# A change to a kernel

A Trainium2 kernel in raw Bass. Each change is traced through the code before it is run; then its result is given, and at the end why.

## The inputs

From the reference program:

~~~python
D_MODEL = 1024
BATCH = 1
SEQ = 128
DEPTH = 1
DEC_BATCH = 1
DEC_SEQ = 1024
PAST_LEN = 128
GRID_W = 64
CHUNK = 128
EPS = 1e-6
SSD_HEADS = 8
SSD_HEADDIM = 64
SSD_WIDTH = SSD_HEADS * SSD_HEADDIM
SSD_GROUPS = 2
SSD_STATE = 128
SSD_CONV = 5
XBC_DIM = SSD_WIDTH + 2 * SSD_GROUPS * SSD_STATE
RET_HEADS = 8
RET_KDIM = 64
RET_VDIM = 64
RET_QK_WIDTH = RET_HEADS * RET_KDIM
RET_V_WIDTH = RET_HEADS * RET_VDIM
ROPE_BASE = 10000.0
MIX_WIDTH = SSD_WIDTH + RET_V_WIDTH
PROJ_WIDTH = SSD_WIDTH + XBC_DIM + 2 * SSD_HEADS + 2 * RET_QK_WIDTH + 2 * RET_V_WIDTH
PEER_HEADS = 8
PEER_NKEYS = 128
PEER_EXPERTS = PEER_NKEYS * PEER_NKEYS
PEER_QDIM = 256
PEER_HALF = PEER_QDIM // 2
PEER_TOPK = 16
PEER_BLOCK = 128
kernel_name = 'hybrid_ssd_retention_peer_diffusion_step'
~~~

The reference program's inputs, by name, type and shape:

~~~text
x_prompt: float32 [1, 128, 1024]
x_sample: float32 [1, 1024, 1024]
state_ssd_fwd: float32 [1, 1, 8, 64, 128]
state_ssd_bwd: float32 [1, 1, 8, 64, 128]
state_ret_fwd: float32 [1, 1, 8, 64, 64]
state_ret_bwd: float32 [1, 1, 8, 64, 64]
c: float32 [1, 1024]
c_ctx: float32 [1024]
w_mod: float32 [1, 1024, 6144]
b_mod: float32 [1, 6144]
ln1_w: float32 [1, 1024]
w_in: float32 [1, 1024, 3600]
conv_w: float32 [1, 5, 1024]
conv_b: float32 [1, 1024]
dt_bias_f: float32 [1, 8]
dt_bias_b: float32 [1, 8]
a_log_f: float32 [1, 8]
a_log_b: float32 [1, 8]
d_skip: float32 [1, 8]
ssm_norm_w: float32 [1, 512]
ret_logit_f: float32 [1, 8]
ret_logit_b: float32 [1, 8]
ret_gn_w: float32 [1, 512]
ret_gn_b: float32 [1, 512]
w_out: float32 [1, 1024, 1024]
ln2_w: float32 [1, 1024]
peer_wq: float32 [1, 1024, 2048]
peer_keys: float32 [1, 8, 2, 128, 128]
peer_u: float32 [1, 16384, 1024]
peer_v: float32 [1, 16384, 1024]
lnf_w: float32 [1024]
~~~

## The kernel

This version passes the check below. Parts that the changes do not touch are left out, as marked.

~~~python
from contextlib import ExitStack
import numpy as np
import concourse.bass as bass
from concourse import mybir
F32 = mybir.dt.float32
F32R = mybir.dt.float32r
U32 = mybir.dt.uint32
ALU = mybir.AluOpType
ACT = mybir.ActivationFunctionType
AXX = mybir.AxisListType.X
UPTO = 99
P = 128
D = 1024
KD = D // P
NT = 9
T = NT * P
HEADS = 8
HD = 64
W_ = HEADS * HD
# ... lines 20 to 30 left out
class Chain:
    def __init__(self, eng, sem):
        self.eng, self.sem, self.base, self.n, self.per = eng, sem, 0, 0, None
# ... lines 34 to 40 left out
        self.base, self.n = n * self.per, 0
    def link(self, ins):
        ins.then_inc(self.sem, 1)
        self.n += 1
        self.eng.wait_ge(self.sem, self.base + self.n)
# ... lines 46 to 50 left out
def clear_sems(nc, sems):
    nums = sorted(s.num for s in sems)
    with nc.Block() as block:
        @block.gpsimd
        def _(pool):
            first = nums[0]
            for a, b in zip(nums, nums[1:] + [None]):
                if b != a + 1:
                    pool.sem_clear(range(first, a + 1))
                    first = b
def bcast_rows(row, n=P):
    return bass.AP(tensor=row.tensor, offset=row.offset, ap=[[0, n]] + list(row.ap)[-1:])
def modulation(nc, g):
    GW = 512
    NG = 6 * D // GW
    with ExitStack() as ctx:
        sb = lambda n, s, d=F32: ctx.enter_context(nc.sbuf_tensor(n, s, d))
# ... lines 68 to 117 left out
        def _(dve):
# ... lines 119 to 121 left out
            with dve.Fori(0, NG // 3) as i:
                for s in range(3):
                    dve.wait_ge(group_done, i * 3 + s + 1)
                    cols = bass.ds(i * (3 * GW) + s * GW, GW)
                    dve.tensor_tensor(row[:, cols], g.ps[s][0:2, :], bm[:, cols], ALU.add).then_inc(row_done, 1)
            dve.wait_ge(cols_done, 1)
            m = g.ps[3][:, 0:4 * KD * 2].rearrange("p (v k s) -> p v k s", v=4, k=KD)
            for v in range(2):
                own.link(dve.tensor_copy(g.shift[:, v], m[:, 2 * v]))
                own.link(dve.scalar_tensor_tensor(g.gain[:, v], m[:, 2 * v + 1], 1.0, lnc[:, v], ALU.add, ALU.mult))
def norm_transpose(nc, g, v):
    with ExitStack() as ctx:
        sb = lambda n, s, d=F32: ctx.enter_context(nc.sbuf_tensor(n, s, d))
        sems = []
        sem = lambda n: new_sem(nc, ctx, f"nt{v}_{n}", sems)
        xn = [sb(f"xn{v}{i}", [P, D]) for i in range(2)]
        junk = sb(f"ntjunk{v}", [P, D])
        ss, rs = sb(f"ntss{v}", [P, NT]), sb(f"ntrs{v}", [P, NT])
        chain_sem, ms_ready, root_done, rstd_ready = sem("chain"), sem("ms"), sem("root"), sem("rstd")
# ... lines 141 to 156 left out
        def _(act):
            act.sem_inc(banks_free_a, 2)
            act.wait_ge(ms_ready, 1)
            act.activation(rs[:], ss[:], ACT.Sqrt).then_inc(root_done, 1)
            def body(t, s, seq):
                act.wait_ge(turned, t + 1)
                for k in range(H):
                    a = act.activation(g.hT[:, k, bass.ds(t * P, P)], g.ps[4 * s + k // 4][:, (k % 4) * P:(k % 4 + 1) * P],
                                       ACT.Identity, bias=g.shift[:, v, k, seq:seq + 1], scale=g.gain[:, v, k, seq:seq + 1])
# ... lines 166 to 168 left out
        def _(dve):
# ... lines 170 to 173 left out
            for t in range(NT):
                own.link(dve.tensor_tensor_reduce(junk[:], g.X[:, t, :], g.X[:, t, :], 1.0, 0.0, ALU.mult, ALU.add,
                                                  ss[:, t:t + 1]))
            own.link(dve.tensor_scalar(ss[:], ss[:], 1.0 / D, EPS, ALU.mult, ALU.add))
            dve.sem_inc(ms_ready, 1)
            dve.wait_ge(root_done, 1)
# ... lines 180 to 183 left out
            def evac(t, s, seq):
                dve.wait_ge(turned, t + 1)
                for k in range(H, KD):
                    a = dve.tensor_scalar(g.hT[:, k, bass.ds(t * P, P)], g.ps[4 * s + k // 4][:, (k % 4) * P:(k % 4 + 1) * P],
                                          g.gain[:, v, k, seq:seq + 1], g.shift[:, v, k, seq:seq + 1], ALU.mult, ALU.add)
# ... lines 189 to 201 left out
        def _(pe):
            pe.sem_inc(xn_free, 2)
            def body(t, s, seq):
# ... lines 205 to 214 left out
def project_in(nc, g):
    PAD = TAPS // 2
    WID = T + 4 * PAD
    LAT = P + 2 * PAD
    TG = 384
    NB = XBC // P
    NQ = 3
    with ExitStack() as ctx:
        sb = lambda n, s, d=F32: ctx.enter_context(nc.sbuf_tensor(n, s, d))
# ... lines 224 to 228 left out
        cv = [sb(f"cv{i}", [P, T]) for i in range(2)]
# ... lines 230 to 233 left out
        small, wd_loaded, padded, chain_sem, chain_sem_v = sem("small"), sem("wd"), sem("padded"), sem("chain"), sem("chainv")
# ... lines 235 to 292 left out
        def _(pe):
            with pe.Fori(0, NB // 2) as i:
                for s in range(2):
                    pe.wait_ge(wx_loaded[s], i * 16 + 16)
                    pe.wait_ge(banks_free, i * 2 + s + 1)
                    for q in range(T // TG):
                        for k in range(KD):
                            mm = pe.matmul(g.ps[3 * s + q][:, 0:TG], wx[s][:, k, :], g.hT[:, k, q * TG:(q + 1) * TG],
# ... lines 301 to 303 left out
            for t in range(NT):
                for k in range(KD):
                    mm = pe.matmul(g.ps[6][:, 16 * t:16 * t + 16], g.hT[:, k, t * P:(t + 1) * P], wd[:, k, :],
# ... lines 307 to 309 left out
            def group(grp, s):
                pe.wait_ge(wt_loaded[s], (grp // 2) * 16 + 16)
                for t in range(NT):
                    if not (isinstance(grp, int) and t < NQ):
                        pe.wait_ge(tile_copied, grp * NT + (t - NQ + 1))
                    for k in range(KD):
                        mm = pe.matmul(g.ps[t % NQ][:], g.hT[:, k, t * P:(t + 1) * P], wt[s][:, k, :],
# ... lines 317 to 322 left out
        def _(act):
# ... lines 324 to 326 left out
            def copy_in(n, s, i):
# ... lines 328 to 331 left out
                for q in range(1, T // TG):
# ... lines 333 to 336 left out
            def silu(n, s, i):
# ... lines 338 to 340 left out
                act.activation(cv[s][:, P:T], acc[s][:, LAT:LAT + T - P], ACT.Silu, bias=cb[:, bass.ds(n, 1)]).then_inc(chain_sem, 1)
# ... lines 342 to 357 left out
        def _(dve):
# ... lines 359 to 361 left out
            with dve.Fori(0, NB // 2) as i:
                for s in range(2):
# ... lines 364 to 367 left out
                    for tap in range(TAPS):
# ... lines 369 to 372 left out
                        else:
                            z = dve.scalar_tensor_tensor(acc[s][:], x, w, acc[s][:], ALU.mult, ALU.add)
# ... lines 375 to 379 left out
RSC = HD ** -0.5
def decay_terms(nc, g):
    with ExitStack() as ctx:
        sb = lambda n, s, d=F32: ctx.enter_context(nc.sbuf_tensor(n, s, d))
# ... lines 384 to 392 left out
        chain = sem("chain")
# ... lines 394 to 402 left out
        def _(act):
# ... lines 404 to 410 left out
            act.activation(g.EC[:], cum[:], ACT.Exp).then_inc(exps_done, 1)
            act.activation(g.WD[:], c[:], ACT.Exp).then_inc(exps_done, 1)
            act.activation(g.CD[:], g.ps[2][:, 0:16 * NR].rearrange("p (r c) -> p r c", r=NR), ACT.Exp).then_inc(exps_done, 1)
# ... lines 414 to 424 left out
        def _(dve):
            own = Chain(dve, chain)
            dve.wait_ge(loaded, 7 * 16)
            own.link(dve.tensor_tensor(x[:, 0:NT], x[:, 0:NT], bias[:].unsqueeze(1).broadcast_to([P, NT, 16]), ALU.add))
# ... lines 429 to 432 left out
            own.link(dve.tensor_scalar(w[:], u[:], 1.0, None, ALU.add))
# ... lines 434 to 441 left out
            own.link(dve.tensor_tensor(c[:], c[:], m[:], ALU.add))
            own.link(dve.scalar_tensor_tensor(g.DT[:], x[:], 0.0, c[:], ALU.max, ALU.add))
# ... lines 444 to 458 left out
            own.link(dve.tensor_tensor(ef[:], ef[:], eb[:], ALU.add))
# ... lines 460 to 476 left out
def segment(pe, g, q, bank, r):
    mm = pe.matmul(bank[:], g.ident[:], g.mneg[:, q // 2], start=True, stop=False, skip_group_check=True)
    for h in range(4):
        mm = pe.matmul(bank[:, h * P:(h + 1) * P], g.sel[:, 4 * q + h, :], g.cumT[:, bass.ds(r * P, P)],
                       start=False, stop=(h == 3), skip_group_check=True)
    return mm
def heads_bcast(ap):
    return ap.unsqueeze(2).broadcast_to([ap.shape[0], HEADS, HD])
REC = W_ + 2 * P + 2 * W_
def backward_states(nc, g):
    with ExitStack() as ctx:
        sb = lambda n, s, d=F32: ctx.enter_context(nc.sbuf_tensor(n, s, d))
# ... lines 489 to 492 left out
        rec = [sb(f"bwrec{i}", [P, REC]) for i in range(2)]
        rt, rp = sb("bwrt", [P, 2 * W_]), sb("bwrp", [P, 2 * W_])
        rope = sb("rope", [P, NT, 96])
        xw, vw = sb("bwxw", [P, W_]), sb("bwvw", [P, W_])
        tmp, tmpr = sb("bwtmp", [P, W_]), sb("bwtmpr", [HD, W_])
        small, zeroed, loaded = sem("small"), sem("zeroed"), [sem("ld0"), sem("ld1")]
        turned, x_copied, k_ready, xw_ready, vw_ready, states_done, state_ready = (
            sem(n) for n in ("turned", "xcopied", "k", "xw", "vw", "states", "state"))
        rec_stored, out_stored, chain = [sem("rec0"), sem("rec1")], sem("out"), sem("chain")
# ... lines 502 to 510 left out
        def _(sp):
            sp.dma_start(rope[:], g.rope_d.rearrange("(t p) c -> p t c", p=P)).then_inc(small, 16)
            sp.dma_start(g.SB[:, NT, :], g.ssd_bwd_T).then_inc(small, 16)
            sp.dma_start(g.SBr[:, NT, :], g.ret_bwd_T).then_inc(small, 16)
            sp.sem_inc(rec_stored[0], 16)
            sp.sem_inc(rec_stored[1], 16)
            sp.sem_inc(state_ready, 2)
            def load(n, s, t, a, b):
                sp.wait_ge(state_ready, n + 1)
# ... lines 520 to 524 left out
        def _(act):
            def copy(n, s, t, a, b):
                act.wait_ge(turned, n + 1)
                act.wait_ge(rec_stored[s], ((n // 2) * 16 + 16))
                act.activation(rec[s][:, 0:W_], g.ps[0][:], ACT.Copy)
                act.activation(rec[s][:, W_:W_ + 2 * P], g.ps[1][:, 0:2 * P], ACT.Copy).then_inc(x_copied, 1)
                act.wait_ge(x_copied, n + 1)
                act.wait_ge(k_ready, n + 1)
                act.dma_start(g.rec_d[bass.ds(t * P, P), :], rec[s][:]).then_inc(rec_stored[s], 16)
                if isinstance(n, int):
                    act.wait_ge(state_ready, n + 3)
                    act.dma_start(g.ssd_b_out, g.SB[:, b, :]).then_inc(out_stored, 16)
                    act.dma_start(g.ret_b_out, g.SBr[:, b, :]).then_inc(out_stored, 16)
            steps(act, copy)
            act.wait_ge(out_stored, 32)
# ... lines 540 to 542 left out
        def _(pool):
            pool.memset(g.SB[:, 0, :], 0.0).then_inc(zeroed, 1)
            pool.memset(g.SBr[:, 0, :], 0.0).then_inc(zeroed, 1)
            def weigh(n, s, t, a, b):
                pool.wait_ge(loaded[s], (n // 2) * 32 + 32)
                pool.wait_ge(state_ready, n + 2)
                pool.tensor_tensor(vw[:].rearrange("p (h d) -> p h d", h=HEADS), tk[s][:, 2 * W_:].rearrange("p (h d) -> p h d", h=HEADS),
                                   heads_bcast(g.WD[:, NT, 8:16]), ALU.mult).then_inc(vw_ready, 1)
            steps(pool, weigh)
        @block.vector
        def _(dve):
            own = Chain(dve, chain)
            dve.wait_ge(small, 48)
            dve.wait_ge(zeroed, 2)
            def step(n, s, t, a, b):
# ... lines 558 to 563 left out
                dve.tensor_tensor(rp[:].rearrange("p (h c) -> p h c", c=HD), qk.rearrange("p (h c) -> p h c", c=HD),
                                  rope[:, bass.ds(t, 1), 0:64].broadcast_to([P, 16, HD]), ALU.mult)
                own.link(dve.tensor_tensor(v4(rt[:], 0), v4(qk, 1), sin, ALU.mult))
                own.link(dve.tensor_tensor(v4(rt[:], 1), v4(qk, 0), sin, ALU.mult))
                out = rec[s][:, W_ + 2 * P:REC]
                own.link(dve.tensor_tensor(v4(out, 0), v4(rp[:], 0), v4(rt[:], 0), ALU.subtract))
                own.link(dve.tensor_tensor(v4(out, 1), v4(rp[:], 1), v4(rt[:], 1), ALU.add))
                dve.sem_inc(k_ready, 1)
                dve.wait_ge(x_copied, n + 1)
                dve.tensor_tensor(xw[:].rearrange("p (h d) -> p h d", h=HEADS), rec[s][:, 0:W_].rearrange("p (h d) -> p h d", h=HEADS),
                                  g.WD[:, bass.ds(t, 1), 8:16].rearrange("p o h -> p (o h)").unsqueeze(2).broadcast_to([P, HEADS, HD]),
                                  ALU.mult).then_inc(xw_ready, 1)
                own.link(dve.tensor_tensor(tmp[:].rearrange("p (h d) -> p h d", h=HEADS),
                                           g.SB[:, bass.ds(a, 1), :].rearrange("p o (h d) -> p (o h) d", h=HEADS),
                                           g.CD[:, bass.ds(t, 1), 8:16].rearrange("p o h -> p (o h)").unsqueeze(2).broadcast_to([P, HEADS, HD]),
                                           ALU.mult))
                own.link(dve.tensor_tensor(tmpr[:].rearrange("p (h d) -> p h d", h=HEADS),
                                           g.SBr[:, bass.ds(a, 1), :].rearrange("p o (h d) -> p (o h) d", h=HEADS),
                                           heads_bcast(g.CD[0:HD, NT, 8:16]), ALU.mult))
                dve.wait_ge(states_done, n + 1)
                if not isinstance(n, int):
                    dve.wait_ge(out_stored, 32)
                own.link(dve.tensor_tensor(g.SB[:, bass.ds(b, 1), :].rearrange("p o c -> p (o c)"), tmp[:], g.ps[2][:], ALU.add))
                own.link(dve.tensor_tensor(g.SBr[:, bass.ds(b, 1), :].rearrange("p o c -> p (o c)"), tmpr[:], g.ps[3][0:HD, :], ALU.add))
                dve.sem_inc(state_ready, 1)
            steps(dve, step)
        @block.tensor
        def _(pe):
            def step(n, s, t, a, b):
                pe.wait_ge(loaded[s], (n // 2) * 32 + 32)
                pe.wait_ge(state_ready, n + 2)
# ... lines 595 to 598 left out
                for gr in range(2):
                    pe.matmul(g.ps[2][:, gr * 256:(gr + 1) * 256], rec[s][:, W_ + gr * P:W_ + (gr + 1) * P],
                              xw[:, gr * 256:(gr + 1) * 256], start=True, stop=True)
                pe.wait_ge(vw_ready, n + 1)
                pe.wait_ge(k_ready, n + 1)
                for h in range(HEADS):
                    k = rec[s][:, W_ + 2 * P + W_ + h * HD:][:, 0:HD]
                    mm = pe.matmul(g.ps[3][0:HD, h * HD:(h + 1) * HD], k, vw[:, h * HD:(h + 1) * HD], start=True, stop=True)
                mm.then_inc(states_done, 1)
            steps(pe, step)
def forward_scan(nc, g):
    with ExitStack() as ctx:
        sb = lambda n, s, d=F32: ctx.enter_context(nc.sbuf_tensor(n, s, d))
        sems = []
        sem = lambda n: new_sem(nc, ctx, f"fw_{n}", sems)
        zvg = [sb(f"zvg{i}", [P, 3 * W_]) for i in range(2)]
        bc = [sb(f"bc{i}", [P, 4, P]) for i in range(2)]
        rec = [sb(f"fwrec{i}", [P, REC]) for i in range(2)]
        qkT = sb("qkT", [HD, 16, P])
# ... lines 618 to 625 stand in the diff
        ycat, yT = sb("ycat", [P, 2 * W_]), sb("yT", [P, KD, P])
        st = sb("fwst", [P, 9])
# ... lines 628 to 641 stand in the diff
        block = ctx.enter_context(nc.Block())
        def steps(eng, body):
            body(0, 0, 0, 0)
            with eng.Fori(0, (NT - 1) // 2) as i:
                body(i * 2 + 1, 1, 1, i * 2 + 2)
                body(i * 2 + 2, 0, 1, i * 2 + 3)
        @block.sync
        def _(sp):
            for dst, src in ((skip[:], bcast_rows(g.skip_row)), (nw[:], bcast_rows(g.ssm_w)), (gw[:], bcast_rows(g.gn_w)),
                             (gb[:], bcast_rows(g.gn_b)), (g1[:, 0], bcast_rows(g.mod_d[0, 2 * D:3 * D])),
                             (g1[:, 1], bcast_rows(g.mod_d[1, 2 * D:3 * D])), (wo, g.w_out.rearrange("(k p) n -> p k n", p=P))):
                sp.dma_start(dst, src).then_inc(small, 16)
            sp.sem_inc(mixed, 2)
            sp.sem_inc(x_stored[0], 16)
            sp.sem_inc(x_stored[1], 16)
            def load(n, s, seq, b):
                sp.wait_ge(mixed, n + 1)
                sp.wait_ge(x_stored[s], (n // 2) * 16 + 16)
                rows = bass.ds(n * P, P)
                for dst, src in ((zvg[s][:, 0:W_], g.tok_d[rows, 0:W_]), (zvg[s][:, W_:], g.tok_d[rows, 3 * W_:5 * W_]),
                                 (bc[s][:], g.xbc_d[4 * P:, :].rearrange("(c p) t -> p c t", p=P)[:, :, rows]),
                                 (rec[s][:], g.rec_d[rows, :]), (xt[s][:], g.x_all[rows, :])):
                    sp.dma_start(dst, src).then_inc(loaded[s], 16)
# ... lines 665 to 674 stand in the diff
        @block.gpsimd
        def _(pool):
            pool.wait_ge(small, 7 * 16)
# ... lines 678 to 692 stand in the diff
            def step(n, s, seq, b):
                act.wait_ge(loaded[s], (n // 2) * 80 + 80)
                act.wait_ge(qkT_done, n + 1)
                if not isinstance(n, int):
                    act.wait_ge(new_states, n)
                for q in range(4):
                    z = act.activation(qkT[:, 4 * q:4 * q + 4, :].rearrange("p h t -> p (h t)"), g.ps[q][0:HD, :], ACT.Copy)
                    z.then_inc(qkT_ready, 1)
                if not isinstance(n, int):
                    act.wait_ge(M_ready, n)
                for q in range(4):
                    act.wait_ge(seg_done, n * 4 + q + 1)
                    for h in range(4):
                        c = 4 * q + h
                        z = act.activation(dec[:, c, :], g.ps[(5, 6, 7, 0)[q]][:, h * P:(h + 1) * P], ACT.Exp,
                                           bias=g.NC[:, bass.ds(n, 1), c])
                    z.then_inc(dec_ready, 1)
                if not isinstance(n, int):
# ... lines 711 to 732 stand in the diff
            def link(ins):
                ins.then_inc(chain, 1)
                own.n += 1
                dve.wait_ge(chain, own.base + own.n + PRE)
            def step(n, s, seq, b):
                own.step(n)
                dve.wait_ge(loaded[s], (n // 2) * 80 + 80)
                dve.wait_ge(dec_ready, n * 4 + 2)
                link(dve.tensor_tensor(dec[:, 0:8, :], dec[:, 0:8, :], row8(g.DT, n, 0).unsqueeze(2).broadcast_to([P, HEADS, P]), ALU.mult))
                dve.wait_ge(d1_ready, n + 1)
                link(dve.tensor_tensor(dec[:, 0:8, :], dec[:, 0:8, :], dec[:, 8:16, :], ALU.add))
                dve.wait_ge(st_done, n + 1)
                for gr in range(2):
                    z = dve.tensor_tensor(M[:, 4 * gr:4 * gr + 4, :], dec[:, 4 * gr:4 * gr + 4, :],
                                          g.ps[4][:, gr * P:(gr + 1) * P].unsqueeze(1).broadcast_to([P, 4, P]), ALU.mult)
                    link(z)
                dve.sem_inc(M_ready, 1)
                dve.wait_ge(sr_done, n + 1)
                for q in range(2):
# ... lines 752 to 773 stand in the diff
                link(dve.tensor_tensor(h8(r[:]), h8(r[:]), heads_bcast(mean[:]), ALU.subtract))
                link(dve.tensor_tensor(r2[:], r[:], r[:], ALU.mult))
                link(dve.tensor_reduce(st[:, 1:9], h8(r2[:]), AXX, ALU.add))
                link(dve.tensor_scalar(st[:, 1:9], st[:, 1:9], 1.0 / HD, EPS, ALU.mult, ALU.add))
                dve.sem_inc(ms_ready, 1)
                dve.wait_ge(new_states, n + 1)
# ... lines 780 to 788 stand in the diff
                dve.scalar_tensor_tensor(ycat[:, 0:W_], y[:], st[:, 0:1], nw[:], ALU.mult, ALU.mult)
                link(dve.tensor_tensor(h8(r[:]), h8(r[:]), heads_bcast(st[:, 1:9]), ALU.mult))
                link(dve.tensor_tensor(r[:], r[:], gw[:], ALU.mult))
# ... lines 792 to 810 stand in the diff
            def step(n, s, seq, b):
                first = isinstance(n, int)
# ... lines 813 to 819 stand in the diff
                mm.then_inc(st_done, 1)
                for c in range(16):
# ... lines 822 to 835 stand in the diff
                pe.wait_ge(zeroed, 1)
                for gr in range(2):
                    c = bc[s][:, 2 + gr, :]
                    cols = slice(gr * 256, (gr + 1) * 256)
# ... lines 840 to 859 stand in the diff
                for h in range(HEADS):
                    cols = slice(h * HD, (h + 1) * HD)
# ... lines 862 to 867 stand in the diff
                mm.then_inc(yT_done, 1)
                pe.wait_ge(yT_ready, n + 1)
                for q in range(2):
                    for k in range(KD):
# ... lines 872 to 877 stand in the diff
        sb = lambda n, s, d=F32: ctx.enter_context(nc.sbuf_tensor(n, s, d))
        sems = []
        sem = lambda n: new_sem(nc, ctx, f"es_{n}", sems)
        wq = [sb(f"wq{i}", [P, KD, P]) for i in range(2)]
        qT = [sb(f"qT{i}", [P, T]) for i in range(2)]
        keys = sb("keys", [P, NH, NKEY])
        small, w_loaded, hT_stored = sem("small"), [sem("w0"), sem("w1")], sem("hst")
        q_done, qT_ready, s_done, s_copied = sem("q"), sem("qT"), sem("s"), sem("sc")
# ... lines 886 to 891 left out
        def _(sp):
# ... lines 893 to 895 left out
            sp.dma_start(g.h2T_d, g.hT[:]).then_inc(hT_stored, 16)
# ... lines 897 to 902 left out
        def _(pe):
            def query(n, s, i):
                pe.wait_ge(w_loaded[s], i * 16 + 16)
                for b in range(T // TG):
                    for k in range(KD):
                        mm = pe.matmul(g.ps[3 * s + b][:, 0:TG], wq[s][:, k, :], g.hT[:, k, b * TG:(b + 1) * TG],
                                       start=(k == 0), stop=(k == KD - 1))
                mm.then_inc(q_done, 1)
            def score(n, s):
                pe.wait_ge(qT_ready, n + 1)
                for j, (a, b) in enumerate(PARTS):
                    bank = bank_of(s, j)
                    pe.wait_ge(s_copied, n * 3 + j + 1)
                    for t in range(a, b):
                        mm = pe.matmul(g.ps[bank][:, (t - a) * P:(t - a + 1) * P], qT[s][:, t * P:(t + 1) * P],
# ... lines 918 to 929 left out
        def _(act):
            with act.Fori(0, NH // 2) as i:
                for s in range(2):
                    n = i * 2 + s
                    act.wait_ge(q_done, n + 1)
                    for b in range(T // TG):
# ... lines 936 to 938 left out
        def _(dve):
            dve.sem_inc(s_copied, 2)
            with dve.Fori(0, NH // 2) as i:
                for s in range(2):
                    n = i * 2 + s
                    for j, (a, b) in enumerate(PARTS):
# ... lines 945 to 947 left out
def select_experts(nc, g):
    NH = 2 * HEADS
    with ExitStack() as ctx:
        sb = lambda n, s, d=F32: ctx.enter_context(nc.sbuf_tensor(n, s, d))
# ... lines 952 to 963 left out
        small, copied, top_ready, exp_ready, ab_ready, hit_ready, out_ready, turned, done, chain, pchain = (
            sem(n) for n in ("small", "copied", "top", "exp", "ab", "hit", "out", "turned", "done", "chain", "pchain"))
# ... lines 966 to 980 left out
        def _(act):
            act.sem_inc(done, 1)
            def copy(n, s):
                if not isinstance(n, int):
# ... lines 985 to 994 left out
        def _(pool):
            pool.wait_ge(small, 16)
            def tile(n, s):
                pool.wait_ge(ab_ready, n + 1)
                if not isinstance(n, int):
# ... lines 1000 to 1002 left out
                pool.tensor_tensor(ppad[:], iota16[:, 0:1], iota16[:, 0:1], ALU.add)
# ... lines 1004 to 1011 left out
        def _(dve):
            own = Chain(dve, chain)
            link = own.link
            dve.wait_ge(small, 16)
            def tile(n, s):
# ... lines 1017 to 1036 left out
                link(dve.tensor_tensor(cand[:], b4[:, :, 0, :].unsqueeze(3).broadcast_to([P, HEADS, TOPK, TOPK]),
                                       b4[:, :, 1, :].unsqueeze(2).broadcast_to([P, HEADS, TOPK, TOPK]), ALU.add))
                rounds(lambda i: cand[:, i].rearrange("p a b -> p (a b)"), lambda i: top[:, i, :], lambda i: pos[:, i, :], HEADS)
                if not isinstance(n, int):
# ... lines 1041 to 1052 left out
                link(dve.tensor_reduce(out3[:, 1], hit[1][:], AXX, ALU.add))
                dve.wait_ge(exp_ready, n + 1)
                link(dve.tensor_reduce(den[:], o, AXX, ALU.add))
# ... lines 1056 to 1058 left out
                link(dve.tensor_reduce(out3[:, 0], hit[0][:], AXX, ALU.add))
# ... lines 1060 to 1070 left out
def dense_gates(nc, g):
    G, B = 8, 2
    RT = P // G
    with ExitStack() as ctx:
        sb = lambda n, s, d=F32: ctx.enter_context(nc.sbuf_tensor(n, s, d))
# ... lines 1076 to 1079 left out
        out = [sb(f"gates{i}", [P, NKEY, P]) for i in range(2)]
# ... lines 1081 to 1089 left out
        def hot(eng, ready, makes):
            eng.wait_ge(small, 16)
            with eng.Fori(0, T // (2 * G)) as i:
# ... lines 1093 to 1117 left out
        def _(pe):
            with pe.Fori(0, T // (2 * G)) as i:
# ... lines 1120 to 1129 left out
        def _(act):
            act.sem_inc(copied, 2 * B)
            def tile(t, s):
                act.wait_ge(stored[s], (t // 2) * 16 + 16)
                with act.Fori(0, RT // 2) as i:
                    for h in range(2):
                        for b in range(B):
                            act.wait_ge(prod, t * (RT * B) + i * (2 * B) + (h * B + b + 1 + 2 * B))
                            first = i * (2 * G) + (h * G + b * (G // B))
                            act.activation(out[s][:, :, bass.ds(first, G // B)].rearrange("p c t -> p t c"),
                                           g.ps[2 * h + b][:].rearrange("p (t c) -> p t c", c=P), ACT.Copy).then_inc(copied, 1)
            tiles(act, tile)
def experts(nc, g):
    TG, NE = 384, NKEY
    NB = T // TG
    with ExitStack() as ctx:
        sb = lambda n, s, d=F32: ctx.enter_context(nc.sbuf_tensor(n, s, d))
# ... lines 1147 to 1149 left out
        h_hi, h_lo = sb("h_hi", [P, KD, T], F32R), sb("h_lo", [P, KD, T], F32R)
        uw, u_hi, u_lo = pair("uw", [P, KD, P]), pair("u_hi", [P, KD, P], F32R), pair("u_lo", [P, KD, P], F32R)
        vw, v_hi, v_lo = pair("vw", [P, D]), pair("v_hi", [P, D], F32R), pair("v_lo", [P, D], F32R)
        gt, a, a_hi, a_lo = pair("gt", [P, T]), pair("ga", [P, T]), pair("a_hi", [P, T], F32R), pair("a_lo", [P, T], F32R)
# ... lines 1154 to 1156 left out
        (h_hi_ready, h_lo_ready, u_hi_ready, u_lo_ready, v_hi_ready, v_lo_ready, s_done, act_done, a_ready, a_hi_ready,
         a_lo_ready, y_done, y_added, zeroed) = (
# ... lines 1159 to 1164 left out
        def load_v(sp, e, s):
            sp.dma_start(vw[s][:], g.peer_v[:, bass.ds(e, 1), :].rearrange("p o d -> p (o d)")).then_inc(v_loaded[s], 16)
# ... lines 1167 to 1196 left out
        def _(act):
# ... lines 1198 to 1203 left out
            def block_(j, s, last=False):
                e = j * 2 + s
                act.wait_ge(s_done, e + 1)
                if not isinstance(j, int):
# ... lines 1208 to 1213 left out
                if not isinstance(j, int) or j > 0:
# ... lines 1215 to 1217 left out
                act.activation(v_hi[s][:], vw[s][:], ACT.Copy).then_inc(v_hi_ready, 1)
# ... lines 1219 to 1228 left out
        def _(pool):
# ... lines 1230 to 1234 left out
            def low(j, s, last=False):
# ... lines 1236 to 1239 left out
                pool.tensor_tensor(v_lo[s][:], vw[s][:], f(v_hi[s][:]), ALU.subtract).then_inc(v_lo_ready, 1)
# ... lines 1241 to 1246 left out
        def _(dve):
            dve.memset(g.Y[:], 0.0).then_inc(zeroed, 1)
# ... lines 1249 to 1252 left out
            dve.wait_ge(zeroed, 1)
# ... lines 1254 to 1261 left out
            def add(j):
                for m in range(YP):
                    dve.wait_ge(y_done, j * YP + m + 1)
                    y = g.Y[:, m // 2, (m % 2) * 512:(m % 2 + 1) * 512]
                    dve.tensor_tensor(y, y, g.ps[6 + m % 2][:], ALU.add).then_inc(y_added, 1)
# ... lines 1267 to 1269 left out
            with dve.Fori(1, NE // 2) as j:
                gate(j, 0)
                dve.wait_ge(y_added, j * YP - YP + 2)
                add(j - 1)
# ... lines 1274 to 1277 left out
            add(NE // 2 - 1)
        @block.tensor
        def _(pe):
            def hidden(j, s):
# ... lines 1282 to 1284 left out
                if not isinstance(j, int):
                    pe.wait_ge(act_done, e - 1)
                for b in range(NB):
                    cols = slice(b * TG, (b + 1) * TG)
                    for k in range(KD):
                        for i, (u, h) in enumerate(((u_hi, h_hi), (u_hi, h_lo), (u_lo, h_hi))):
                            mm = pe.matmul(g.ps[3 * s + b][:, 0:TG], u[s][:, k, :], h[:, k, cols],
                                           start=(k == 0 and i == 0), stop=(k == KD - 1 and i == 2))
                mm.then_inc(s_done, 1)
            def output(j):
                pe.wait_ge(a_lo_ready, j * 2 + 2)
                pe.wait_ge(v_lo_ready, j * 2 + 2)
                for m in range(YP):
                    pe.wait_ge(y_added, j * YP + m + 1)
                    rows, cols = slice((m // 2) * P, (m // 2 + 1) * P), slice((m % 2) * 512, (m % 2 + 1) * 512)
                    for s in range(2):
                        for i, (x, v) in enumerate(((a_hi, v_hi), (a_hi, v_lo), (a_lo, v_hi))):
                            mm = pe.matmul(g.ps[6 + m % 2][:], x[s][:, rows], v[s][:, cols],
# ... lines 1303 to 1312 left out
def final_norm(nc, g):
    with ExitStack() as ctx:
        sb = lambda n, s, d=F32: ctx.enter_context(nc.sbuf_tensor(n, s, d))
        sems = []
        sem = lambda n: new_sem(nc, ctx, f"fn_{n}", sems)
        x = sb("fnx", [P, NT, D])
        g2, lnf, junk = sb("g2", [P, 2, D]), sb("lnfw", [P, D]), sb("fnjunk", [P, D])
        ss = sb("fnss", [P, NT])
        small, loaded, chain, ms_ready, root_done, stored = (sem(n) for n in ("small", "ld", "chain", "ms", "root", "st"))
# ... lines 1322 to 1324 left out
        def _(sp):
            for dst, src in ((g2[:, 0], bcast_rows(g.mod_d[0, 5 * D:6 * D])), (g2[:, 1], bcast_rows(g.mod_d[1, 5 * D:6 * D])),
                             (lnf[:], bcast_rows(g.lnf)), (x[:], g.x1_d.rearrange("(t p) d -> p t d", p=P))):
                sp.dma_start(dst, src).then_inc(small, 16)
            with sp.Fori(0, NT) as t:
                sp.wait_ge(chain, t + (3 * NT + 2))
# ... lines 1331 to 1333 left out
        def _(act):
            act.wait_ge(ms_ready, 1)
            act.activation(ss[:], ss[:], ACT.Sqrt).then_inc(root_done, 1)
        @block.vector
        def _(dve):
            own = Chain(dve, chain)
            dve.wait_ge(small, 64)
            for t in range(NT):
                seq = min(t, 1)
                own.link(dve.tensor_tensor(junk[:], g.Y[:, t], g2[:, seq], ALU.mult))
                own.link(dve.tensor_tensor(x[:, t], x[:, t], junk[:], ALU.add))
                own.link(dve.tensor_tensor_reduce(junk[:], x[:, t], x[:, t], 1.0 / D, EPS, ALU.mult, ALU.add, ss[:, t:t + 1]))
            dve.sem_inc(ms_ready, 1)
            dve.wait_ge(root_done, 1)
# ... lines 1348 to 1350 left out
def program(nc, g, ctx):
    sb = lambda n, s, d=F32: ctx.enter_context(nc.sbuf_tensor(n, s, d))
    g.ps = [ctx.enter_context(nc.psum_tensor(f"ps{i}", [P, 512], F32)) for i in range(8)]
    g.ident = sb("ident", [P, P])
    g.gain, g.shift = sb("gain", [P, 2, KD, 2]), sb("shift", [P, 2, KD, 2])
    with nc.sbuf_tensor("hT", [P, KD, T], F32) as g.hT:
        with nc.sbuf_tensor("X0", [P, NT, D], F32) as g.X:
# ... lines 1358 to 1360 left out
        with ExitStack() as mixer:
            sb = lambda n, s, d=F32: mixer.enter_context(nc.sbuf_tensor(n, s, d))
            g.DT, g.EC, g.WD, g.CD, g.NC = (sb(n, [P, NR, 16]) for n in ("DT", "EC", "WD", "CD", "NC"))
            g.sel, g.mneg = sb("sel", [16, 16, P]), sb("mneg", [P, 2, 4 * P])
            g.cumT, g.Dret = sb("cumT", [16, NR * P]), sb("Dret", [P, HEADS, P])
            g.SB, g.SBr = sb("SB", [P, NT + 1, W_]), sb("SBr", [HD, NT + 1, W_])
# ... lines 1367 to 1369 left out
        with nc.sbuf_tensor("X1", [P, NT, D], F32) as g.X:
# ... lines 1371 to 1390 left out
def kernel(**inputs):
# ... lines 1392 to 1447 left out
    turn = lambda a: f(a.reshape(-1, HEADS, HD).transpose(1, 2, 0)[None, None])
    return (f(y[None, :P]), f(y[None, P:]), turn(r["ssd_f_out"]), turn(r["ssd_b_out"]), turn(r["ret_f_out"]), turn(r["ret_b_out"]))
~~~

## The check

Each version is built for the chip and then run in the instruction-level simulator with its race detector on. The run must end, and the outputs must be finite and agree with the reference within bounds. A version can fail by a data race, a semaphore race, a deadlock, NaN or inf, wrong values, a read of memory that it has not written, or a refusal by the build. The simulator fills memory that was never written with NaN and refuses most reads of bytes that still belong to an earlier tile. The race detector takes semaphore waits and drains, with what follows from them, as order. Queue order serves between TensorE's matmuls and transposes, except in the row-tile case below; on another engine it does not order a compute instruction's write after an earlier compute instruction's read, whatever the distance. It also counts as data races, when nothing orders them, two engines on one PSUM bank and 32-partition quadrant, reads included; two matmuls from different row tiles of one tiling mode into one bank and quadrant; and two Pool instructions in which different Q7 cores both read or both write the same 16 partitions, the cores being counted from each operand's start partition. A wait on an engine's compute instruction covers its earlier compute instructions. Most reads of SBUF or PSUM bytes last written under another tensor's name are refused, padding included.

## Change 1, to the kernel above

~~~diff
--- before.py
+++ after.py
@@ -618,8 +618,9 @@
         dec = sb("dec", [P, 16, P])
         M, Mr = dec[:, 0:8, :], sb("Mr", [P, HEADS, P])
         xt = [sb(f"fwx{i}", [P, D]) for i in range(2)]
-        sf, sfr = sb("sf", [P, W_]), sb("sfr", [HD, W_])
-        xw, vw, xd = sb("fwxw", [P, W_]), sb("fwvw", [P, W_]), sb("xd", [P, W_])
+        sf, sr = sb("sf", [P, W_]), sb("sr", [HD, HEADS, 2, HD])
+        sfr = sr[:, :, 0, :]
+        xw, vw = sb("fwxw", [P, W_]), sb("fwvw", [P, W_])
         y, t1, t2 = sb("y", [P, W_]), sb("t1", [P, W_]), sb("t2", [P, W_])
         r, r2 = sb("r", [P, W_]), sb("r2", [P, W_])
         gate = sb("gate", [P, 2, W_])
@@ -628,14 +629,14 @@
         mean = sb("mean", [P, HEADS])
         skip, nw, gw, gb = (sb(f"fw{n}", [P, W_]) for n in ("skip", "nw", "gw", "gb"))
         g1 = sb("g1", [P, 2, D])
-        wo = g.hT[:, :, 0:D]
+        wo, gained = g.hT[:, :, 0:D], g.hT[:, :, D:T]
         small, loaded, x_stored = sem("small"), [sem("ld0"), sem("ld1")], [sem("xs0"), sem("xs1")]
         (qkT_done, qkT_ready, st_done, seg_done, dec_ready, d1_ready, M_ready, sr_done, Mr_ready, ssd_done, ret_done,
-         weighed, xd_ready, y_read, r_read, new_states, state_ready, gates_ready, ms_ready, root_done, ycat_ready,
-         yT_done, yT_ready, out_done, mixed, out_stored, chain, zeroed) = (
+         weighed, xd_ready, new_states, state_ready, gates_ready, ms_ready, root_done, ycat_ready,
+         yT_done, yT_ready, out_done, mixed, out_stored, chain, zeroed, mixchain) = (
             sem(n) for n in ("qkTd", "qkTr", "std", "seg", "dec", "d1", "M", "sr", "Mr", "ssd", "ret",
-                             "weighed", "xd", "yread", "rread", "news", "state", "gates", "ms", "root", "ycat",
-                             "yTd", "yTr", "outd", "mixed", "outst", "chain", "zeroed"))
+                             "weighed", "xd", "news", "state", "gates", "ms", "root", "ycat",
+                             "yTd", "yTr", "outd", "mixed", "outst", "chain", "zeroed", "mixchain"))
         h8 = lambda ap: ap.rearrange("p (h d) -> p h d", h=HEADS)
         row8 = lambda tt, t, d: tt[:, bass.ds(t, 1), 8 * d:8 * d + 8].rearrange("p o h -> p (o h)")
         ctx.callback(clear_sems, nc, sems)
@@ -665,10 +666,10 @@
                 if isinstance(n, int):
                     sp.wait_ge(state_ready, 1)
                     sp.dma_start(g.ssd_f_out, sf[:]).then_inc(out_stored, 16)
-                    sp.dma_start(g.ret_f_out, sfr[:]).then_inc(out_stored, 16)
+                    sp.dma_start(g.ret_f_out.rearrange("n (h d) -> n h d", h=HEADS), sfr).then_inc(out_stored, 16)
                     sp.wait_ge(out_stored, 32)
                     sp.dma_start(sf[:], g.ssd_fwd_T).then_inc(out_stored, 16)
-                    sp.dma_start(sfr[:], g.ret_fwd_T).then_inc(out_stored, 16)
+                    sp.dma_start(sfr, g.ret_fwd_T.rearrange("n (h d) -> n h d", h=HEADS)).then_inc(out_stored, 16)
             steps(sp, load)
             for s in range(2):
                 sp.wait_ge(x_stored[s], 16 * (NT // 2 + 2 - s))
@@ -678,15 +679,17 @@
             def step(n, s, seq, b):
                 pool.wait_ge(loaded[s], (n // 2) * 80 + 80)
                 if not isinstance(n, int):
-                    pool.wait_ge(state_ready, n)
-                    pool.wait_ge(y_read, n)
+                    pool.wait_ge(new_states, n)
                 x8 = h8(rec[s][:, 0:W_])
                 pool.tensor_tensor(h8(xw[:]), x8, row8(g.WD, n, 0).unsqueeze(2).broadcast_to([P, HEADS, HD]), ALU.mult).then_inc(weighed, 1)
                 pool.tensor_tensor(h8(vw[:]), h8(zvg[s][:, W_:2 * W_]), heads_bcast(g.WD[:, NT, 0:8]), ALU.mult).then_inc(weighed, 1)
-                pool.tensor_tensor(xd[:], rec[s][:, 0:W_], skip[:], ALU.mult).then_inc(xd_ready, 1)
+                pool.tensor_copy(sr[:, :, 1, :], g.SBr[:, bass.ds(b, 1), :].rearrange("p o (h d) -> p (o h) d", h=HEADS)).then_inc(weighed, 1)
                 pool.wait_ge(dec_ready, n * 4 + 4)
                 pool.tensor_tensor(dec[:, 8:16, :], dec[:, 8:16, :],
                                    row8(g.DT, n, 1).unsqueeze(2).broadcast_to([P, HEADS, P]), ALU.mult).then_inc(d1_ready, 1)
+                if not isinstance(n, int):
+                    pool.wait_ge(ycat_ready, n)
+                pool.tensor_tensor(y[:], rec[s][:, 0:W_], skip[:], ALU.mult).then_inc(xd_ready, 1)
             steps(pool, step)
         @block.scalar
         def _(act):
@@ -711,22 +714,24 @@
                     act.wait_ge(ycat_ready, n)
                 act.activation(gate[:, 0, :], zvg[s][:, 0:W_], ACT.Silu)
                 act.activation(gate[:, 1, :], zvg[s][:, 2 * W_:], ACT.Silu).then_inc(gates_ready, 1)
+                if not isinstance(n, int):
+                    turn(n - 1, 1 - s)
                 act.wait_ge(ms_ready, n + 1)
                 act.activation(st[:], st[:], ACT.Sqrt).then_inc(root_done, 1)
+            def turn(n, s):
                 act.wait_ge(yT_done, n + 1)
-                if not isinstance(n, int):
-                    act.wait_ge(mixed, n + 2)
                 for q in range(2):
                     z = act.activation(yT[:, 4 * q:4 * q + 4, :].rearrange("p k t -> p (k t)"), g.ps[(3, 5)[q]][:], ACT.Copy)
                 z.then_inc(yT_ready, 1)
                 act.wait_ge(mixed, n + 3)
                 act.dma_start(g.x1_d[bass.ds(n * P, P), :], xt[s][:]).then_inc(x_stored[s], 16)
             steps(act, step)
+            turn(NT - 1, 0)
         @block.vector
         def _(dve):
             own = Chain(dve, chain)
             own.link(dve.memset(sf[:], 0.0))
-            own.link(dve.memset(sfr[:], 0.0))
+            own.link(dve.memset(sfr, 0.0))
             dve.sem_inc(zeroed, 1)
             dve.wait_ge(small, 7 * 16)
             PRE = own.n
@@ -752,22 +757,27 @@
                     link(dve.tensor_tensor(Mr[:, 4 * q:4 * q + 4, :].rearrange("p h t -> p (h t)"),
                                            g.Dret[:, 4 * q:4 * q + 4, :].rearrange("p h t -> p (h t)"), g.ps[1 + q][:], ALU.mult))
                 dve.sem_inc(Mr_ready, 1)
+                if not isinstance(n, int):
+                    mix(n - 1, 1 - s)
                 dve.wait_ge(ssd_done, n + 1)
                 dve.tensor_tensor(h8(t1[:]), h8(g.ps[3][:]), row8(g.EC, n, 0).unsqueeze(2).broadcast_to([P, HEADS, HD]), ALU.mult)
                 link(dve.tensor_tensor(h8(t2[:]), h8(g.ps[5][:]), row8(g.EC, n, 1).unsqueeze(2).broadcast_to([P, HEADS, HD]), ALU.mult))
                 link(dve.tensor_tensor(t1[:], t1[:], g.ps[6][:], ALU.add))
                 dve.wait_ge(xd_ready, n + 1)
-                link(dve.tensor_tensor(t2[:], t2[:], xd[:], ALU.add))
-                dve.sem_inc(y_read, 1)
+                link(dve.tensor_tensor(t2[:], t2[:], y[:], ALU.add))
                 link(dve.tensor_tensor(y[:], t1[:], t2[:], ALU.add))
                 dve.wait_ge(gates_ready, n + 1)
                 link(dve.tensor_tensor(y[:], y[:], gate[:, 0, :], ALU.mult))
                 link(dve.tensor_tensor_reduce(t1[:], y[:], y[:], 1.0 / W_, EPS, ALU.mult, ALU.add, st[:, 0:1]))
                 dve.wait_ge(ret_done, n + 1)
-                dve.tensor_tensor(h8(r[:]), h8(g.ps[7][:]), heads_bcast(g.EC[:, NT, 0:8]), ALU.mult)
-                link(dve.tensor_tensor(h8(r2[:]), h8(g.ps[0][:]), heads_bcast(g.EC[:, NT, 8:16]), ALU.mult))
+                for d, rr in enumerate((r, r2)):
+                    for q, bank in enumerate((7, 0)):
+                        z = dve.tensor_tensor(h8(rr[:])[:, 4 * q:4 * q + 4, :], g.ps[bank][:].rearrange("p (h f d) -> p h f d", f=2, d=HD)[:, :, d, :],
+                                              heads_bcast(g.EC[:, NT, 8 * d:8 * d + 8])[:, 4 * q:4 * q + 4, :], ALU.mult)
+                        z.then_inc(chain, 1)
+                        own.n += 1
+                dve.wait_ge(chain, own.base + own.n + PRE)
                 link(dve.tensor_tensor(r[:], r[:], g.ps[4][:], ALU.add))
-                dve.sem_inc(r_read, 1)
                 link(dve.tensor_tensor(r[:], r[:], r2[:], ALU.add))
                 link(dve.tensor_reduce(mean[:], h8(r[:]), AXX, ALU.add))
                 link(dve.tensor_scalar(mean[:], mean[:], 1.0 / HD, None, ALU.mult))
@@ -780,9 +790,9 @@
                 if not isinstance(n, int):
                     dve.wait_ge(out_stored, 64)
                 dve.tensor_tensor(h8(sf[:]), h8(sf[:]), row8(g.CD, n, 0).unsqueeze(2).broadcast_to([P, HEADS, HD]), ALU.mult)
-                link(dve.tensor_tensor(h8(sfr[:]), h8(sfr[:]), heads_bcast(g.CD[0:HD, NT, 0:8]), ALU.mult))
+                link(dve.tensor_tensor(sfr, sfr, heads_bcast(g.CD[0:HD, NT, 0:8]), ALU.mult))
                 dve.tensor_tensor(sf[:], sf[:], g.ps[1][:], ALU.add)
-                link(dve.tensor_tensor(sfr[:], sfr[:], g.ps[2][0:HD, :], ALU.add))
+                link(dve.tensor_tensor(sfr, sfr, h8(g.ps[2][0:HD, :]), ALU.add))
                 dve.sem_inc(state_ready, 1)
                 dve.wait_ge(root_done, n + 1)
                 link(dve.reciprocal(st[:], st[:]))
@@ -792,19 +802,17 @@
                 link(dve.tensor_tensor(r[:], r[:], gb[:], ALU.add))
                 link(dve.tensor_tensor(ycat[:, W_:], r[:], gate[:, 1, :], ALU.mult))
                 dve.sem_inc(ycat_ready, 1)
+            def mix(n, s):
                 dve.wait_ge(out_done, n + 1)
-                dve.tensor_tensor(t1[:], g.ps[6][:], g1[:, seq, 0:512], ALU.mult)
-                link(dve.tensor_tensor(t2[:], g.ps[7][:], g1[:, seq, 512:], ALU.mult))
-                for q, tt in enumerate((t1, t2)):
-                    x = xt[s][:, q * 512:(q + 1) * 512]
-                    z = dve.tensor_tensor(x, x, tt[:], ALU.add)
-                    if q == 0:
-                        z.then_inc(chain, 1)
-                        own.n += 1
-                    else:
-                        link(z)
+                gain = lambda q: g1[:, bass.ds((n + 7) // 8, 1), q * 512:(q + 1) * 512].rearrange("p o (k c) -> p (o k) c", c=P)
+                for q in range(2):
+                    dve.tensor_tensor(gained[:, 4 * q:4 * q + 4, :], g.ps[6 + q][:].rearrange("p (k c) -> p k c", c=P), gain(q), ALU.mult).then_inc(mixchain, 1)
+                dve.wait_ge(mixchain, n * 3 + 2)
+                dve.tensor_tensor(xt[s][:].rearrange("p (k c) -> p k c", c=P), xt[s][:].rearrange("p (k c) -> p k c", c=P), gained, ALU.add).then_inc(mixchain, 1)
+                dve.wait_ge(mixchain, n * 3 + 3)
                 dve.sem_inc(mixed, 1)
             steps(dve, step)
+            mix(NT - 1, 0)
         @block.tensor
         def _(pe):
             pe.wait_ge(small, 7 * 16)
@@ -813,7 +821,6 @@
                 pe.wait_ge(loaded[s], (n // 2) * 80 + 80)
                 if not first:
                     pe.wait_ge(state_ready, n)
-                    pe.wait_ge(yT_ready, n)
                 qk = W_ + 2 * P
                 for gr in range(2):
                     mm = pe.matmul(g.ps[4][:, gr * P:(gr + 1) * P], bc[s][:, gr, :], bc[s][:, 2 + gr, :], start=True, stop=True)
@@ -822,14 +829,14 @@
                     mm = pe.transpose(g.ps[c // 4][0:HD, (c % 4) * P:(c % 4 + 1) * P], rec[s][:, qk + c * HD:qk + (c + 1) * HD], g.ident[:])
                 mm.then_inc(qkT_done, 1)
                 for q in range(4):
-                    if q == 1 and not first:
-                        pe.wait_ge(mixed, n + 2)
                     if q == 3:
                         pe.wait_ge(qkT_ready, n * 4 + 4)
                     segment(pe, g, q, g.ps[(5, 6, 7, 0)[q]], n).then_inc(seg_done, 1)
                 for h in range(HEADS):
                     mm = pe.matmul(g.ps[1 + h // 4][:, (h % 4) * P:(h % 4 + 1) * P], qkT[:, 8 + h, :], qkT[:, h, :], start=True, stop=True)
                 mm.then_inc(sr_done, 1)
+                if not first:
+                    project(n - 1)
                 pe.wait_ge(dec_ready, n * 4 + 1)
                 if not first:
                     pe.wait_ge(out_stored, 64)
@@ -840,20 +847,21 @@
                     pe.matmul(g.ps[3][:, cols], c, sf[:, cols], start=True, stop=True)
                     pe.matmul(g.ps[5][:, cols], c, g.SB[:, bass.ds(b, 1), cols].rearrange("p o c -> p (o c)"), start=True, stop=True)
                 pe.wait_ge(M_ready, n + 1)
+                if not first:
+                    pe.wait_ge(mixed, n + 2)
                 for h in range(HEADS):
                     cols = slice(h * HD, (h + 1) * HD)
                     mm = pe.matmul(g.ps[6][:, cols], M[:, h, :], rec[s][:, cols], start=True, stop=True)
                 mm.then_inc(ssd_done, 1)
+                pe.wait_ge(weighed, n * 3 + 3)
                 for h in range(HEADS):
-                    cols = slice(h * HD, (h + 1) * HD)
-                    pe.matmul(g.ps[7][:, cols], qkT[:, h, :], sfr[:, cols], start=True, stop=True)
-                    pe.matmul(g.ps[0][:, cols], qkT[:, h, :], g.SBr[:, bass.ds(b, 1), cols].rearrange("p o c -> p (o c)"), start=True, stop=True)
+                    pe.matmul(g.ps[(7, 0)[h // 4]][:, (h % 4) * P:(h % 4 + 1) * P], qkT[:, h, :],
+                              sr[:, h].rearrange("p f d -> p (f d)"), start=True, stop=True)
                 pe.wait_ge(Mr_ready, n + 1)
                 for h in range(HEADS):
                     cols = slice(h * HD, (h + 1) * HD)
                     mm = pe.matmul(g.ps[4][:, cols], Mr[:, h, :], zvg[s][:, W_ + h * HD:W_ + (h + 1) * HD], start=True, stop=True)
                 mm.then_inc(ret_done, 1)
-                pe.wait_ge(weighed, n * 2 + 2)
                 for gr in range(2):
                     cols = slice(gr * 256, (gr + 1) * 256)
                     pe.matmul(g.ps[1][:, cols], rec[s][:, W_ + gr * P:W_ + (gr + 1) * P], xw[:, cols], start=True, stop=True)
@@ -862,6 +870,7 @@
                     k = rec[s][:, qk + W_ + h * HD:qk + W_ + (h + 1) * HD]
                     mm = pe.matmul(g.ps[2][0:HD, cols], k, vw[:, cols], start=True, stop=True)
                 mm.then_inc(new_states, 1)
+            def project(n):
                 pe.wait_ge(ycat_ready, n + 1)
                 for k in range(KD):
                     mm = pe.transpose(g.ps[(3, 5)[k // 4]][:, (k % 4) * P:(k % 4 + 1) * P], ycat[:, k * P:(k + 1) * P], g.ident[:])
@@ -872,6 +881,7 @@
                         mm = pe.matmul(g.ps[6 + q][:], yT[:, k, :], wo[:, k, q * 512:(q + 1) * 512], start=(k == 0), stop=(k == KD - 1))
                 mm.then_inc(out_done, 1)
             steps(pe, step)
+            project(NT - 1)
 def expert_scores(nc, g):
     TG, NH = 384, 2 * HEADS
     with ExitStack() as ctx:
~~~

### Trace

1. The hunks, in order.
- Buffers: `sfr` becomes the view `sr[:, :, 0, :]`. `xd` is gone. `gained` is `hT[:, :, 1024:1152]`.
- Semaphores: `y_read` and `r_read` go, `mixchain` comes.
- sync: DMAs of `sfr` take an `n h d` shape.
- Pool: waits on `new_states`, copies `SBr` into `sr[:, :, 1, :]` (third `weighed`), and writes the skip product into `y` after `ycat_ready`.
- ACT: the `yT` copy and the x store move into `turn(n - 1, 1 - s)`, after the gates of step n.
- DVE: `mix(n - 1, 1 - s)` runs after `Mr_ready`; the reads of banks 7 and 0 are split by f; `sfr` is updated as 3-D.
- PE: the waits `yT_ready, n` and the early `mixed, n + 2` go. `project(n - 1)` comes after `sr_done`. The ret matmuls become 128 wide, in banks 7 and 0. `weighed` is waited to 3n+3.

2. Who writes `sr` before its first read? Half 0 gets DVE's memset, and `zeroed` precedes the PE's use. Half 1 gets Pool's copy of all 64x8x64 values, with `weighed` 3 at n=0, 6 at n=1 and 27 at n=8. Each step makes three `weighed` increments, so the counts agree. The next copy waits for `new_states` n, which follows the PE reads of step n-1. Pool touches only SBUF here. This closes.

3. Are the ret columns right? Head h goes to bank 7 for h<4, else bank 0, at (h%4)*128, laid out forward 64 then backward 64. DVE reads `(h f d)` with f=0 into `r` scaled by `EC[..., 0:8]`, and f=1 into `r2` scaled by `EC[..., 8:16]`. Each bank holds 4x128 = 512 fp32, exactly one bank. Four chain increments are counted before one wait. The values agree with the old ones.

4. Is `gained` clear of `wo`? `wo` is columns 0..1023 and `gained` is 1024..1151, with T = 1152. Its bytes are written by DVE under the name `hT` before they are read. `mixchain` gets three increments per tile: for n=0 the waits are 2 and 3, for n=8 they are 26 and 27. The gain index (n+7)//8 gives 0 for n=0, 1 for n=1, and 1 for n=8 (15//8). The next product write follows the previous wait of n*3+3. No fault here.

5. Can `y` be overwritten early? Pool writes it at step n after `ycat_ready` n, and DVE's last read of `y`, the scaling into `ycat`, precedes that increment. DVE then waits `xd_ready` n+1. This is ordered.

6. Is there a cycle at n=1? PE: `project(0)` waits `ycat_ready` 1, set by DVE in step 0. It then waits `yT_ready` 1, which ACT gives in `turn(0, 0)` after four exps and the gates. Those exps need `seg_done` 5..8 (issued before `project`), `new_states` 1 and `M_ready` 1. DVE: `mix(0)` waits `out_done` 1, then `mixed` becomes 3, which releases ACT's `mixed` n+3 = 3, PE's `n + 2` = 3 and sync's load 2. Pool's `d1_ready` depends on `dec_ready` 8. At the tail, `project(8)`, `turn(8, 0)` and `mix(8, 0)` use `ycat_ready` 9, `yT_done` 9 and `mixed` 11. No cycle appears.

7. Do the first PE writes of step n meet old readers, now that `yT_ready` and the early `mixed` waits are gone? `state_ready` n follows DVE's reads of banks 3, 5, 6, 7, 0, 4, 1 and 2 in step n-1. The projection of tile n-2 was read from banks 6 and 7 in `mix(n - 2)`, also earlier in DVE's step n-1, before `state_ready` n. Segments 1 and 2 into banks 6 and 7 are therefore safe.

8. The moved `project(n - 1)` now sits in the middle of step n. Which banks does it enter, and who is reading them? Its first writes are `g.ps[(3, 5)[k // 4]]`: k=0..3 in bank 3, k=4..7 in bank 5. Bank 3 held the q=3 transposes, which ACT copies out, and PE waited `qkT_ready` n*4+4 before segment 3. Bank 3 closes.

9. Bank 5 holds segment q=0 of this same step, by `g.ps[(5, 6, 7, 0)[q]]`. ACT reads it in four `Exp` activations after `seg_done` n*4+1 and only then increments `dec_ready`. PE's guard for that read is `pe.wait_ge(dec_ready, n * 4 + 1)`, and that line now stands after `project(n - 1)`. For n=1 the PE waits before transpose k=4 are `loaded[1]` 80, `state_ready` 1, `qkT_ready` 8 and `ycat_ready` 1. The `qkT_ready` increments come before ACT's exps in ACT's stream. `state_ready` 1 and `ycat_ready` 1 are DVE's increments from step 0, and no DVE wait in step 0 concerns ACT's step 1. Could `sr_done` or `seg_done` help? They are PE's own increments and bind no reader. So nothing orders the k=4 transpose into bank 5 after ACT's exp of bank 5.

10. Is it ordered the other way? ACT's exp waits `seg_done` 5, `M_ready` 1 and `new_states` 1, none of which follows `project(0)`. The pair is unordered in both directions, over partitions 0..127, with the same bytes rewritten. The Trainium skill's PSUM page says two engines on the same bank and 32-partition quadrant at once collide, with no stall by the hardware. The same holds at n=3, where the bound would be `dec_ready` 13, and at n=8, where it would be 33. Before the change, `project` ended the step, where that wait had been passed.

11. Do banks 6 and 7 suffer likewise? The output matmuls wait `yT_ready` n, which ACT posts in `turn(n - 1)` after all four exps of step n, so both banks are free. Later writes to banks 3 and 5 also follow `yT_ready`. In that part only bank 5's transposes are exposed.

12. Weighing: no build fault, cycle or unwritten read turned up. The missing order on bank 5 holds in every step from n=1, because no semaphore chain joins the two accesses on any schedule. Wrong decay values could follow from the same overlap, but the detector should meet the unordered pair first. The forecast is a data race between PE's transposes of `ycat` and ACT's `Exp` on bank 5.

Verdict before the run: it fails with a data race (chance of passing: 4 in 100).

### Result

The version failed with a data race.

~~~text
PsumBankConflict: PSUM bank conflict (core 0): PE WRITE(ps5) and the earlier Activation READ(ps5) both use PSUM bank 5, partitions 0-31, and nothing orders them: the earlier instruction is Activation instruction #224 and engine PE is only synchronized with Activation instructions through #220.
Prior Instruction I-2693 : ACT Activation out=[dt.float32@dec_set+384:[[2048, 128], [1, 128]]] in=[dt.float32@ps5_set+384:[[512, 128], [1, 128]], dt.float32@NC_set:R[Activation_tmp_2691][[160, 128], [16, 1]], 1, 0] func=ActivationFunctionType.Exp  update:S[fw_dec]++1
Current Instruction I-3622 :  PE Matmult out=[dt.float32@ps5_set:[[512, 128], [1, 128]]] in=[dt.float32@ident_set:[[128, 128], [1, 128]], dt.float32@ycat_set+512:[[1024, 128], [1, 128]]] start_tensor_calc=True stop_tensor_calc=True is_transpose=True tile_size=(128, 128) tile_position=(0, 0) 
~~~

## Trying a fix

Step 9 found it. Activation #224 (I-2693) is the fourth bank 5 `Exp`, `dec+384`, posting `fw_dec`; PE knows Activation only through #220, the preceding `qkT` copy. PE's I-3622 reads `ycat+512`, hence k=4. The moved `project(n - 1)` needs `dec_ready` n*4+1 before it.

~~~diff
--- before.py
+++ after.py
@@ -836,7 +836,7 @@
                     mm = pe.matmul(g.ps[1 + h // 4][:, (h % 4) * P:(h % 4 + 1) * P], qkT[:, 8 + h, :], qkT[:, h, :], start=True, stop=True)
                 mm.then_inc(sr_done, 1)
+                pe.wait_ge(dec_ready, n * 4 + 1)
                 if not first:
                     project(n - 1)
-                pe.wait_ge(dec_ready, n * 4 + 1)
                 if not first:
                     pe.wait_ge(out_stored, 64)
~~~

The fourth exp of bank 5 carries the counted increment, so every PE write in `project` now follows all four reads. ACT reaches it through `new_states` n, `M_ready` n and `seg_done` 4n+1, all issued before the wait, so no cycle arises. Banks 6 and 7 stay behind `yT_ready`, and no count or space changes. What remains is a second fault that the first hid, perhaps in the interleaved halves of `sr` or the chain counts. Chance of passing: 88 in 100.

The patched version passed the check.

The run confirms that the bank 5 conflict is gone and that no second fault showed in the simulator; the patched version was not run on a chip. The one moved wait cures the fault. It gives up overlap between `project(n - 1)`'s bank 3 transposes, k=0..3, and ACT's bank 5 exps. The wait could instead stand just before k=4, with the tail call `project(NT - 1)` left out of it; step 0, which calls no `project`, would then still need an order of its own, such as its own `dec_ready` wait, before its matmuls of `g.SB` into bank 5.

## Why change 1 failed

The deciding rule, that two engines on one bank and quadrant need an order, is the check's. Before the change `project` ended the step, behind both the `dec_ready` and the `M_ready` waits. On a chip an overlap can give a collision error and wrong reads, and an early transpose would overwrite decay exponents that the `Exp` has not yet read, so values can be wrong; the version was not run there.

The trace in hindsight. The forecast was right, and by the real cause: step 9 decided it, and its waits and bounds recount. Step 10 holds as well. The patched version keeps every other line of the change, so its pass supports, in the simulator and with the wait moved, what the trace closed: the `weighed` counts, the `gained` columns, the reuse of `y`, the absence of a cycle, and banks 3, 6 and 7. No second fault was named.

To carry over. When a block of PE work is moved to an earlier place in a pipelined step, list each PSUM bank it writes and find, before its first write into that bank, what orders it after the last access by every other engine, in the same step or an earlier one.
